# A change to a kernel

A Trainium2 kernel in Tile. Each change is traced through the code before it is run; then its result is given, and at the end why.

## The inputs

From the reference program:

~~~python
D_MODEL = 1024
BATCH = 1
SEQ = 256
DEPTH = 1
CHUNK = 64
EPS = 1e-6
D_CONV = D_MODEL
CONV_K = 31
SSM_EXPAND = 2
D_INNER = SSM_EXPAND * D_MODEL
SSM_HEADDIM = 64
SSM_HEADS = D_INNER // SSM_HEADDIM
SSM_GROUPS = 4
SSM_HPG = SSM_HEADS // SSM_GROUPS
SSM_STATE = 128
SSM_CONV_K = 4
N_BRANCHES = 2
IN_GLU = 2 * D_CONV
IN_Z = D_INNER
IN_XBC = D_INNER + 2 * SSM_GROUPS * SSM_STATE
IN_DT = SSM_HEADS
IN_GATE = N_BRANCHES * D_MODEL
D_IN_PROJ = IN_GLU + IN_Z + IN_XBC + IN_DT + IN_GATE
MOE_GROUPS = 8
MOE_EXPERTS_PER_GROUP = 8
N_EXPERTS = MOE_GROUPS * MOE_EXPERTS_PER_GROUP
MOE_TOP_K = 2
D_FF_EXPERT = D_MODEL // 2
MOE_BLOCK = 128
DEPTH_2 = 2
MLA_HEADS = 8
MLA_NOPE = 64
MLA_ROPE = 32
MLA_QK = MLA_NOPE + MLA_ROPE
MLA_V = 64
MLA_Q_RANK = 384
MLA_KV_RANK = 256
ROPE_BASE = 10000.0
Q_BLOCK = 128
GLA_HEADS = 4
GLA_DK = 64
GLA_DV = 128
GLA_GATE_RANK = 16
GLA_TAU = 16.0
GLA_CHUNK = 64
S5_CH = 512
S5_GROUP = 16
S5_GROUPS = S5_CH // S5_GROUP
S5_STATE = 64
def setup_inputs(seed=0):
    out = dict(first_inputs(seed))
    for name, value in second_inputs(seed + 1).items():
        if name != "x":
            out[name + "_2"] = value
    return out
def setup_inputs(seed=0):
    import zlib
    import numpy as np
    out = dict(_drawn_inputs(seed))
    spreads = {}
    factors = {'norm1_g': 7.474,
     'cv_dw_b': 8.0,
     'cv_ln_g': 8.0,
     'cv_ln_b': 8.0,
     'ssm_conv_b': 8.0,
     'd_skip': 99.575,
     'ssm_norm_g': 8.0,
     'b_grp': 8.0,
     'b_er': 7.026,
     'norm1_g_2': 2.864,
     'mla_q_norm_g_2': 8.0,
     'mla_kv_norm_g_2': 8.0,
     'mla_q_head_g_2': 8.0,
     'mla_k_head_g_2': 8.0,
     'gla_b_gate_2': 2.951,
     'gla_out_g_2': 5.898,
     's5_lam_re_2': 64.0,
     's5_lam_im_2': 16.573,
     's5_b_re_2': 31.744,
     's5_b_im_2': 31.768,
     's5_c_re_2': 32.36,
     's5_c_im_2': 32.544,
     's5_log_dt_2': 21.202,
     's5_b_glu_2': 58.622,
     'gate_b_2': 8.0,
     'norm2_g_2': 4.143}
    for name, (base, spread) in spreads.items():
        noise = np.random.default_rng([zlib.crc32(name.encode()), seed]).standard_normal(out[name].shape)
        drawn = base * np.exp(spread * noise) if base else spread * noise
        out[name] = jnp.asarray(drawn.astype(out[name].dtype))
    for name, factor in factors.items():
        out[name] = (out[name] * factor).astype(out[name].dtype)
    return out
~~~

## The kernel

This version passes the check below. Parts that the changes do not touch are left out, as marked.

~~~python
import heapq
import math
from contextlib import ExitStack
import numpy as np
import concourse.bass as bass
import concourse.tile as tile
import concourse.bacc as bacc
from concourse import mybir
F32 = mybir.dt.float32
F32R = mybir.dt.float32r
I32 = mybir.dt.int32
AF = mybir.ActivationFunctionType
OP = mybir.AluOpType
# ... lines 14 to 20 left out
OF_CELL = [k for k in range(NCHUNK) for _ in range(CHUNKS[k] // CELL)]
# ... lines 22 to 31 left out
    def rearrange(self, *a, **k):
        return Bank(self.v, self.ap.rearrange(*a, **k))
    def to_broadcast(self, s):
        return Bank(self.v, self.ap.to_broadcast(s))
    def bitcast(self, d):
        return Bank(self.v, self.ap.bitcast(d))
# ... lines 38 to 83 left out
class Pool:
    def __init__(self, flow, bufs=1):
        self.flow, self.bufs, self.rings = flow, bufs, {}
# ... lines 87 to 90 left out
    def tile(self, shape, dtype=F32, name=None, tag=None, bufs=None):
        n = 1
        for s in shape[1:]:
            n *= s
        tag = tag or name
        r = self.rings.get(tag)
        if r is None:
            r = self.rings[tag] = [n, [self.flow.alloc(n, dtype is F32R) for _ in range(bufs or self.bufs)], 0]
        assert n <= r[0], (tag, n, r[0])
        off = r[1][r[2] % len(r[1])]
        r[2] += 1
        return self.flow.view(off, shape, dtype)
    def close(self):
        for n, offs, _ in self.rings.values():
            for o in offs:
                self.flow.free(o, n)
        self.rings = {}
class Flow:
    def __init__(self, tc, ctx):
# ... lines 110 to 118 left out
        self.kinds = [[] for _ in range(NCHUNK)]
# ... lines 120 to 124 left out
        self.V = Engine(self, "DVE", nc.vector)
        self.S = Engine(self, "ACT", nc.scalar)
        self.G = Engine(self, "POOL", nc.gpsimd)
        self.T = Engine(self, "PE", nc.tensor)
        self.D = Engine(self, "SP", nc.sync)
# ... lines 130 to 134 left out
        self.base = 0
# ... lines 136 to 147 left out
    def reset(self):
# ... lines 149 to 151 left out
        self.r = [[] for _ in range(n)]
# ... lines 153 to 184 left out
    def turn_over(self, k, rounded):
# ... lines 186 to 188 left out
        self.kinds[k].append(F32R if rounded else F32)
# ... lines 190 to 207 left out
    def pool(self, bufs=1):
        p = Pool(self, bufs)
        return p
# ... lines 211 to 250 left out
    def record(self, alts, a, k):
# ... lines 252 to 257 left out
        if self.fused is not None and self.fused.alts:
            o, i = self.fused, len(self.ops) - 1
            o.more.append((alts, a, k))
# ... lines 261 to 277 left out
        self.ops.append(o)
# ... lines 279 to 281 left out
    def touch_all(self, i, o, a, k):
        reads, writes = [], []
        for j, x in enumerate(a):
            if isinstance(x, (Bank, bass.AP)):
                (writes if j == 0 else reads).append(x)
        for n, x in k.items():
            if isinstance(x, (Bank, bass.AP)):
                (writes if n in ("accum_out", "out") else reads).append(x)
# ... lines 290 to 293 left out
    def touch(self, i, o, x, write, deps):
        if isinstance(x, Bank):
# ... lines 296 to 299 left out
            if v.writer is None:
                assert write
                o.claims.append(v)
# ... lines 303 to 307 left out
            else:
                v.readers.append(i)
            return
        t = x.tensor
        if t is not self.At and t.name != self.At.name:
            if t.name in self.dram or write:
# ... lines 314 to 317 left out
                if write:
                    self.dram.setdefault(n, []).append(i)
# ... lines 320 to 330 left out
        for c in cells:
            self.last[c >> 1] = self.base + i
        for c in cells:
# ... lines 334 to 340 left out
            elif not self.const[c >> 1]:
                R[c].append(i)
# ... lines 343 to 351 left out
    def cost1(self, eng, op, a, k):
# ... lines 353 to 364 left out
        if eng == "DVE":
# ... lines 366 to 371 left out
            if op == "scalar_tensor_tensor":
                return 69 + 1.04 * n + (60 if not isinstance(a[2], (int, float)) else 0)
            return 69 + 1.04 * n
        if eng == "ACT":
            p = sum(isinstance(k.get(x), bass.AP) for x in ("scale", "bias"))
# ... lines 377 to 408 left out
    def flush(self):
        ops = self.ops
        N = len(ops)
        succ = [[] for _ in range(N)]
        ndep = [0] * N
        for i, o in enumerate(ops):
            ndep[i] = len(o.deps)
            for d in o.deps:
                succ[d].append(i)
        engines = ("PE", "DVE", "ACT", "POOL", "SP")
        free = dict.fromkeys(engines, 0.0)
# ... lines 420 to 429 left out
        for i, o in enumerate(ops):
            for v in o.claims:
                q = (o.prio, v.tag)
                queue.setdefault(q, []).append(i)
                turn[q] = held[q] = 0
        load = dict.fromkeys(engines, 0.0)
        base = {"PE": 9, "*": 0}
        def key(o, i, e):
            p = rank.get(o.prio, base)
# ... lines 439 to 457 left out
        while left:
            best, bt = None, float("inf")
# ... lines 460 to 468 left out
            if best is None:
                bad = [j for j in range(N) if ops[j].done is None][:10]
                for w, q in waiting.items():
                    print(w, [(j, ops[j].alts, ops[j].prio) for j, _ in q][:6])
# ... lines 473 to 487 left out
            while re:
# ... lines 489 to 492 left out
                if len(o.alts) > 1:
                    mine = bt + costs[i][e] + (self.bias if e == "DVE" else 0)
                    other, x = min((max(free[x], bt) + load[x] + extra[x] + costs[i][x] + (self.bias if x == "DVE" else
                                                                                             0), x)
                                   for x, _ in o.alts if x != e)
                    if mine > other + 1e-6:
                        extra[x] += costs[i][x]
                        later.append((kk, i, r))
                        continue
                ok = True
                for v in o.claims:
                    if v.bank is None:
                        q = (o.prio, v.tag)
                        if queue[q][turn[q]] != i or held[q] >= self.caps.get(o.prio, 8):
                            blocked.setdefault(q, []).append((i, e))
# ... lines 508 to 511 left out
                        if not s:
# ... lines 513 to 515 left out
                            else:
                                waiting.setdefault(v.tag, []).append((i, e))
# ... lines 518 to 530 left out
            if pick is None:
                if later:
                    nx = []
                    for kk, i, r in later:
                        t = min(max(free[x], bt) + costs[i][x] for x, _ in ops[i].alts if x != e)
# ... lines 536 to 578 left out
            order.append(pick)
# ... lines 580 to 593 left out
        self.base += N
        self.reset()
T = 256
D = 1024
# ... lines 598 to 605 left out
def setup(K):
    F = K.F
    c = F.constant
    jp = c([128, 128], I32)
    F.G.iota(jp, pattern=[[1, 128]], base=0, channel_multiplier=-1)
    K.ident, K.tri_le, K.tri_gt, K.ones = (c([128, 128]) for _ in range(4))
    F.V.tensor_scalar(K.ident, jp, 0.0, None, op0=OP.is_equal)
    F.V.tensor_scalar(K.tri_le, jp, 0.0, None, op0=OP.is_ge)
    F.V.tensor_scalar(K.tri_gt, jp, 0.0, None, op0=OP.is_lt)
# ... lines 615 to 619 left out
def load_params(K, specs, eng=None):
    F = K.F
    out = {}
    P = F.pool(1)
    for name, ap in specs:
        n = ap.shape[0]
        cols = out[name] = F.constant([128, n])
        for k in range(0, n, 128):
            m = min(n - k, 128)
            t = P.tile([128, 128], F32, tag=f"{name}{k}")
            (eng or F.D).dma_start(t[:m, :], ap[k:k + m, :])
# ... lines 631 to 643 left out
def pair(pool, n, tag, bufs=None):
    return (Stack(pool, n, tag + "h", F32R, bufs), Stack(pool, n, tag + "l", F32R, bufs))
def split_to(K, x, hi, lo, scale=None):
    F = K.F
    if scale is None:
        F.S.copy(hi, x)
        F.VG.tensor_tensor(lo, x, hi.bitcast(F32), op=OP.subtract)
    else:
        F.S.activation(hi, x, AF.Copy, scale=scale)
        F.V.scalar_tensor_tensor(lo, x, scale, hi.bitcast(F32), op0=OP.mult, op1=OP.subtract)
def split(K, w, n):
    hi = K.spl.tile([128, n], F32R, tag="hi")
    lo = K.spl.tile([128, n], F32R, tag="lo")
    sh = list(w.shape[1:])
    if len(sh) == 2:
        hi, lo = (x.rearrange("p (a b) -> p a b", a=sh[0]) for x in (hi, lo))
    split_to(K, w, hi, lo)
    return hi, lo
class Weights:
    def __init__(self, K, src):
        kt, n = src.shape[0] // 128, src.shape[1]
        self.per = max(1, min(kt, 1024 // n))
        if self.per > 4:
            self.per -= self.per % 4
        self.tiles = []
        for k in range(0, kt, self.per):
            m = min(self.per, kt - k)
            t = K.wp.tile([128, m, n], F32, tag="w")
            K.F.D.dma_start(t, src[k * 128:(k + m) * 128].rearrange("(t p) n -> p t n", p=128))
            self.tiles.append(t)
    def part(self, k, m, c):
        return self.tiles[k // self.per][:, k % self.per:k % self.per + m, c]
    def step(self, cols):
        return max(1, min(512 // cols, self.per))
# ... lines 678 to 684 left out
def fm_tiles(K, w, KT, c0, cols, x, out, kx=0, start=True, stop=True, late=False):
# ... lines 686 to 688 left out
    for b in range(0, KT, step):
        m = min(step, KT - b)
        wh, wl = split(K, w.part(b, m, slice(c0, c0 + cols)), m * cols)
        for i in range(m):
            kt = b + i
            first, last = start and kt == 0, stop and kt == KT - 1
            if late:
                mm(out, wh[:, i, :], x[0](kx + kt), start=first, stop=False, skip_group_check=True)
                mm(out, wl[:, i, :], x[0](kx + kt), start=False, stop=False, skip_group_check=True)
                rest.append((wh[:, i, :], x[1](kx + kt), last))
            else:
                mm3(K, out, (wh[:, i, :], wl[:, i, :]), (x[0](kx + kt), x[1](kx + kt)), first, last)
    for l, r, last in rest:
        mm(out, l, r, start=False, stop=last, skip_group_check=True)
def tm_tiles(K, w, KT, n, x, p, k0=0, c0=0):
    step = w.step(n)
    for k in range(0, KT, step):
        m = min(step, KT - k)
        wh, wl = split(K, w.part(k, m, slice(c0, c0 + n)), m * n)
        for i in range(m):
            kt = k + i
            for hh in range(2):
                tk = slice(hh * 128, hh * 128 + 128)
                mm3(K, p[:, hh * n:(hh + 1) * n], (x[0](k0 + kt)[:, tk], x[1](k0 + kt)[:, tk]),
                    (wh[:, i, :], wl[:, i, :]), kt == 0 and hh == 0, kt == KT - 1)
def rsqrt(K, pool, v, shape, out):
    V = K.F.V
# ... lines 716 to 718 left out
    V.tensor_scalar(i, v.bitcast(I32), 1, None, op0=OP.logical_shift_right)
    V.tensor_scalar(out.bitcast(I32), i, -1.0, 1597463007.0, op0=OP.mult, op1=OP.add)
    V.tensor_scalar(a, v, -0.5, None, op0=OP.mult)
    for _ in range(3):
        V.tensor_tensor(t, out, out, op=OP.mult)
        V.tensor_tensor(t, t, a, op=OP.mult)
        V.scalar_tensor_tensor(out, t, 1.5, out, op0=OP.add, op1=OP.mult)
class Stats:
    def __init__(self, K, n, pool, group=4, bufs=3):
        self.K, self.n, self.pool, self.i, self.group, self.bufs = K, n, pool, 0, group, bufs
        self.p = K.F.psum("t")
        self.acc = self.sq = None
    def add(self, x, scale=1.0, square=True):
        F = self.K.F
        two = len(x.shape) == 3
        if square:
            if two or self.i % 2 == 0:
                self.sq = self.pool.tile([128, 2, T], F32, tag="sq", bufs=self.bufs)
            F.S.activation(self.sq if two else self.sq[:, self.i % 2], x, AF.Square, scale=scale)
# ... lines 738 to 756 left out
        for hh in range(2):
# ... lines 758 to 765 left out
    F = K.F
    p = F.psum("t")
    for hh in range(2):
        F.T.matmul(p[:, hh * 128:(hh + 1) * 128], bc(r[:, hh:hh + 1], [128, 128]), K.ident, start=True, stop=True)
    F.V.tensor_copy(out, p[:, :T])
def softplus_neg_abs(K, x, shape, pool):
    F = K.F
    V = F.V
    e, s, q = (pool.tile(shape, F32, tag="sp" + c) for c in "esq")
    F.S.activation(e, x, AF.Abs)
    F.S.activation(e, e, AF.Exp, scale=-1.0)
    V.tensor_scalar(s, e, 2.0, None, op0=OP.add)
    V.reciprocal(s, s)
    V.tensor_tensor(s, s, e, op=OP.mult)
    V.tensor_tensor(e, s, s, op=OP.mult)
# ... lines 781 to 783 left out
    V.scalar_tensor_tensor(q, q, 2.0, s, op0=OP.add, op1=OP.mult)
    return q
def block2_params(K, a, eng=None):
    F = K.F
    c = F.constant
    V = F.V
    K.P2 = load_params(K, [(n, rows(a[n + "_2"])) for n in (
        "norm1_g", "mla_q_norm_g", "mla_kv_norm_g", "gla_b_gate", "gla_out_g", "s5_b_glu", "gate_b", "norm2_g")]
        + [("s5_d", a["s5_d_2"].rearrange("l (t g) i -> (l t) (g i)", g=8)),
           ("lam_re", a["s5_lam_re_2"].rearrange("l (j g) p -> (l j) (g p)", g=2)),
           ("lam_im", a["s5_lam_im_2"].rearrange("l (j g) p -> (l j) (g p)", g=2))], eng)
    eng = eng or F.D
    for n, s in (("gate_b", 0.5), ("gla_out_g", 0.5), ("s5_b_glu", 0.5)):
        V.tensor_scalar(K.P2[n], K.P2[n], s, None, op0=OP.mult)
    K.hg = c([128, 2, 2, 96])
# ... lines 799 to 801 left out
    K.rope = c([128, 2, 2, 16])
    eng.dma_start(K.rope, a["rope"].rearrange("(h p) c f -> p h c f", p=128))
    K.wgate = c([16, 2, 256])
    eng.dma_start(K.wgate, a["gla_w_gate_2"].rearrange("l k n -> k l n"))
    K.ldt = c([128, 64])
    s = a["s5_log_dt_2"]
    eng.dma_start(K.ldt, bass.AP(tensor=s.tensor, offset=s.offset, ap=[[0, 128], [1, 64]]))
    K.cmask = c([128, T])
    V.memset(K.cmask, 1.0)
    V.memset(K.cmask[:, 0::64], 0.0)
    K.negm2 = c([128, 128])
# ... lines 813 to 827 left out
def s5_setup(K):
    F = K.F
    P = K.s5 = F.pool(1)
    K.tab = [[P.tile([128, 8, TB], F32, tag=f"{n}{i}") for i in range(2)] for n in ("tabc", "tabs")]
    K.LC = P.tile([128, 2, 16, 32], F32, tag="LC")
    K.Z = [P.tile([128, 2, 128], F32, tag=f"Z{i}") for i in range(2)]
    K.LB = P.tile([128, 4, 256], F32, tag="LB")
    K.rot = P.tile([128, 2, 16], F32, tag="rot")
    K.sb = P.tile([128, 2, 16, 16], F32, tag="sb")
    K.s5c = [P.tile([128, 16], F32, tag=f"s5c{i}") for i in range(14)]
    F.G.memset(K.LC, 0.0)
    for z in (*K.Z, K.LB):
        F.G.memset(z, 0.0)
def exp_exact(K, x, pool):
    F = K.F
    V = F.V
# ... lines 844 to 850 left out
    F.S.activation(t, r, AF.Tanh, scale=0.5)
    V.tensor_scalar(r, t, -1.0, 1.0, op0=OP.mult, op1=OP.add)
    V.reciprocal(r, r)
    V.scalar_tensor_tensor(x, t, 1.0, r, op0=OP.add, op1=OP.mult)
    for k in range(2):
        V.tensor_scalar(p, n, -126.0, None, op0=OP.max)
        V.tensor_tensor(n, n, p, op=OP.subtract)
        V.tensor_scalar(p, p, 127.0, None, op0=OP.add)
        V.tensor_copy(ni, p)
        V.tensor_scalar(ni, ni, 23, None, op0=OP.logical_shift_left)
        V.tensor_tensor(x, x, ni.bitcast(F32), op=OP.mult)
def s5_prep(K, a, l, eng=None):
    F = K.F
    V = F.V
    st = F.pool(1)
    for i, n in enumerate(("s5_b_re_2", "s5_b_im_2")):
        s = a[n]
        (eng or F.D).dma_start(K.sb[:, i], bass.AP(tensor=s.tensor, offset=s.offset + l * 32768,
                                          ap=[[16, 128], [2048, 16], [1, 16]]))
    cn = st.tile([128, 2, 4, 2, 64], F32, tag="cn")
    for i, n in enumerate(("s5_c_re_2", "s5_c_im_2")):
        s = a[n]
        (eng or F.D).dma_start(cn[:, i, :, 0, :], bass.AP(tensor=s.tensor, offset=s.offset + l * 32768,
# ... lines 874 to 882 left out
    V.tensor_tensor(zr, lr, stp, op=OP.mult)
    V.tensor_tensor(zi, li, stp, op=OP.mult)
# ... lines 885 to 888 left out
    for k in range(NP):
        V.tensor_scalar(ph[:, k], zi, float(2 ** k), None, op0=OP.mult)
# ... lines 891 to 897 left out
    V.tensor_tensor(pn, ph, pn, op=OP.max)
    V.tensor_scalar(pn, pn, -1.0, math.pi / 2, op0=OP.mult, op1=OP.add)
    F.S.activation(e1, zr, AF.Tanh, scale=0.5)
    F.S.activation(pows[:, :, 1, :], ph, AF.Sin)
    F.S.activation(pows[:, :, 0, :], pn, AF.Sin)
    F.S.activation(sn, zi, AF.Sin, scale=0.5)
    V.tensor_scalar(t0, e1, -1.0, 1.0, op0=OP.mult, op1=OP.add)
    V.reciprocal(t0, t0)
    V.scalar_tensor_tensor(e1, e1, 2.0, t0, op0=OP.mult, op1=OP.mult)
    V.tensor_scalar(mag, e1, 1.0, None, op0=OP.add)
    V.scalar_tensor_tensor(cs, sn, -2.0, sn, op0=OP.mult, op1=OP.mult)
    V.tensor_copy(sn, pows[:, 0, 1, :])
    V.tensor_tensor(nr, mag, cs, op=OP.mult)
    V.tensor_tensor(nr, nr, e1, op=OP.add)
    V.tensor_tensor(ni, mag, sn, op=OP.mult)
    V.tensor_tensor(t0, lr, lr, op=OP.mult)
    V.tensor_tensor(t1, li, li, op=OP.mult)
    V.tensor_tensor(t0, t0, t1, op=OP.add)
    V.reciprocal(t0, t0)
    V.tensor_tensor(kr, nr, lr, op=OP.mult)
    V.tensor_tensor(t1, ni, li, op=OP.mult)
    V.tensor_tensor(kr, kr, t1, op=OP.add)
    V.tensor_tensor(kr, kr, t0, op=OP.mult)
    V.tensor_tensor(ki, ni, lr, op=OP.mult)
    V.tensor_tensor(t1, nr, li, op=OP.mult)
    V.tensor_tensor(ki, ki, t1, op=OP.subtract)
    V.tensor_tensor(ki, ki, t0, op=OP.mult)
    K.mag = mag
    for i in range(2):
        C, S = K.tab[0][i], K.tab[1][i]
# ... lines 928 to 948 left out
        V.tensor_tensor(o[0], cr, krb, op=OP.mult)
        V.tensor_tensor(tt[sl], ci, kib, op=OP.mult)
        V.tensor_tensor(o[0], o[0], tt[sl], op=OP.subtract)
        V.tensor_tensor(o[1], cr, kib, op=OP.mult)
        V.tensor_tensor(tt[sl], ci, krb, op=OP.mult)
        V.tensor_tensor(o[1], o[1], tt[sl], op=OP.add)
        V.tensor_scalar(o[1], o[1], -1.0, None, op0=OP.mult)
    st.close()
def s5_scan(K, l, su):
    F = K.F
    V = F.V
    w = F.pool(2)
    for t in range(4):
        py = F.psum("ty")
        Z = K.Z[t % 2]
        for g in range(2):
            sl = slice(64 * g, 64 * g + 64)
            for i in range(2):
                F.G.tensor_copy(Z[sl, i].rearrange("p (j g c) -> p j g c", g=2, c=16)[:, :, g, :],
# ... lines 968 to 978 left out
        for jm in range(4):
# ... lines 980 to 989 left out
            xs.append(x)
# ... lines 991 to 1021 left out
def s5_gelu(K, yv, yp, w):
    F = K.F
    for t in range(4):
        y = yv(t)
        g = w.tile([128, T], F32, tag="LB")
        F.VG.tensor_tensor(g, y, y, op=OP.mult)
        F.VG.tensor_scalar(g, g, 0.044715, 1.0, op0=OP.mult, op1=OP.add)
        F.VG.tensor_tensor(g, g, y, op=OP.mult)
        F.S.activation(g, g, AF.Tanh, scale=math.sqrt(2.0 / math.pi))
        F.V.scalar_tensor_tensor(y, g, 1.0, y, op0=OP.add, op1=OP.mult)
        split_to(K, y, yp[0](t), yp[1](t))
def s5_gate(K, a, l, yv, yp, oc, w):
    F = K.F
    for t2 in range(2):
# ... lines 1036 to 1039 left out
        for i in range(2):
            t = 2 * t2 + i
            th = w.tile([128, T], F32, tag="LB")
            F.S.activation(th, p[:, i * T:(i + 1) * T], AF.Tanh, scale=0.25,
# ... lines 1044 to 1048 left out
def gla(K, a, l, hn, rs, rt, ob):
    F = K.F
    V, S = F.V, F.S
# ... lines 1052 to 1057 left out
    F.lane = "gla"
# ... lines 1059 to 1061 left out
    for t in (qz, kz, AT):
        F.G.memset(t, 0.0)
    F.lane = "main"
# ... lines 1065 to 1069 left out
    F.lane = "gla"
# ... lines 1071 to 1077 left out
    V.scalar_tensor_tensor(x, x, 0.0, sp, op0=OP.min, op1=OP.subtract)
# ... lines 1079 to 1087 left out
    F.VG.tensor_tensor(ebr, eb, rs2, op=OP.mult)
    enb = x
    S.activation(enb, b, AF.Exp, scale=-1.0)
# ... lines 1091 to 1094 left out
    F.lane = "main"
# ... lines 1096 to 1101 left out
    F.lane = "gla"
    kt = w.tile([128, 2, T], F32, tag="spe")
    ke = w.tile([128, 2, T], F32, tag="sps")
    F.VG.tensor_tensor(kt, kr, enb, op=OP.mult)
    F.VG.tensor_tensor(ke, kr, b, op=OP.mult)
    F.lane = "main"
# ... lines 1108 to 1114 left out
    F.lane = "gla"
# ... lines 1116 to 1118 left out
    F.lane = "main"
    gv = w.tile([128, 2, 512], F32, tag="gv")
    for n in range(2):
# ... lines 1122 to 1124 left out
        for hh in range(2):
            S.activation(gv[:, hh, n * 256:(n + 1) * 256], p[:, hh * 256:(hh + 1) * 256], AF.Copy,
                         scale=rt[:, hh:hh + 1])
    F.lane = "gla"
    p = F.psum("t")
    for hh in range(2):
# ... lines 1131 to 1136 left out
    for hh in range(2):
        for h in range(4):
            with F.fuse():
                for cp in range(2):
                    c = 2 * hh + cp
                    F.T.matmul(p[64 * cp:64 * cp + 64, (hh * 4 + h) * 64:(hh * 4 + h) * 64 + 64],
                               kt[:, h // 2, c * 64:(c + 1) * 64], qz[:, h // 2, h % 2, c * 64:(c + 1) * 64],
# ... lines 1144 to 1184 left out
        for hh in range(2):
# ... lines 1186 to 1201 left out
    for n in range(2):
        F.lane = "main"
# ... lines 1204 to 1210 left out
        F.lane = "gla"
        S.activation(th, rv, AF.Tanh, scale=0.5)
        V.scalar_tensor_tensor(th, th, 1.0, rv, op0=OP.add, op1=OP.mult)
        ov = o[:, 2 * n:2 * n + 2, :]
        F.VG.tensor_tensor(ov, ov, th, op=OP.mult)
        split_to(K, ov, ob[0].two(n), ob[1].two(n))
    w.close()
    F.lane = "main"
def head_norm(K, q, g, l):
    F = K.F
    V = F.V
# ... lines 1222 to 1240 left out
        F.VG.tensor_tensor(a[0], x1, c, op=OP.mult)
        F.VG.tensor_tensor(a[1], x2, sn, op=OP.mult)
        F.VG.tensor_tensor(a[2], x1, sn, op=OP.mult)
        F.VG.tensor_tensor(a[3], x2, c, op=OP.mult)
        F.VG.tensor_tensor(x1, a[0], a[1], op=OP.subtract)
        F.VG.tensor_tensor(x2, a[2], a[3], op=OP.add)
    w.close()
def mla_in(K, a, l, hn, rs, w):
# ... lines 1249 to 1257 left out
    for n, (c0, cn) in enumerate(((0, 256), (256, 256), (512, 160))):
# ... lines 1259 to 1264 left out
        for i in range(2):
            t = 2 * n + i
            if t < 5:
# ... lines 1268 to 1270 left out
                split_to(K, c, qn[0](t), qn[1](t), g[t])
# ... lines 1272 to 1279 left out
def mla_attend(K, a, l, qn, rq, kpT, oa, w0):
# ... lines 1281 to 1287 left out
    for n in range(3):
# ... lines 1289 to 1291 left out
        for hh in range(2):
            S.activation(qf[hh][:, n * 256:(n + 1) * 256], p[:, hh * 256:(hh + 1) * 256], AF.Copy,
                         scale=rq[:, 0, hh:hh + 1])
    wk = wload(K, a["mla_w_ukv_2"][l])
    for n in range(4):
        p = F.psum("mm")
        tm_tiles(K, wk, 2, 256, qn, p, k0=3, c0=n * 256)
        pv = p.rearrange("p (a h d) -> p a h d", a=2, h=2)
        for hh in range(2):
            s = rq[:, 1, hh:hh + 1]
            S.activation(k[hh][:, 2 * n:2 * n + 2, 0:64], pv[:, hh, :, 0:64], AF.Copy, scale=s)
            S.activation(v[hh][:, 2 * n:2 * n + 2, :], pv[:, hh, :, 64:128], AF.Copy, scale=s)
# ... lines 1304 to 1313 left out
    for t in range(4):
        pTs, xT = [], []
        for n, x in (("q", q), ("k", k)):
# ... lines 1317 to 1320 left out
            xT.append(w.tile([96, 2, T], F32, tag=n + "T", bufs=2))
            F.S.copy(xT[-1], p[:96].rearrange("p (a b) -> p a b", a=2))
        for h in (2 * t, 2 * t + 1):
# ... lines 1324 to 1335 left out
            for i, (o0, o1) in enumerate(((0, 128), (128, 384))):
                S.activation(pe[:, o0:o1], p[:, o0:o1], AF.Exp, scale=sc, bias=m[:, i:i + 1], accum_out=s[:, i:i + 1])
# ... lines 1338 to 1345 left out
            pTs.append(pT)
# ... lines 1347 to 1357 left out
def gates(K, a, l, br, hn, rs, gt):
    F = K.F
    for q in range(4):
# ... lines 1361 to 1367 left out
        for i in range(2):
            c = 24 * l + 8 * br + 2 * q + i
            F.S.activation(g[:, i, :], g[:, i, :], AF.Tanh, scale=0.5,
                           bias=K.P2["gate_b"][:, c:c + 1])
def branch(K, src, o, gt, m, first, out=None):
    F = K.F
    for q in range(4):
# ... lines 1375 to 1385 left out
        if out is not None:
            split_to(K, mv, out[0].two(q), out[1].two(q))
def block2_start(K):
# ... lines 1389 to 1395 left out
    for t in range(8):
        split_to(K, K.h(t), hn[0](t), hn[1](t), K.P2["norm1_g"][:, t:t + 1])
        st.add(K.h(t))
    st.rstd(D, rt)
# ... lines 1400 to 1409 left out
def block2(K, a, out, hn, rt, rs):
# ... lines 1411 to 1415 left out
    for l in range(2):
# ... lines 1417 to 1460 left out
        for q in range(4):
# ... lines 1462 to 1467 left out
            for t in (2 * q, 2 * q + 1):
                split_to(K, x(t), h2[0](t), h2[1](t), P["norm2_g"][:, 8 * l + t:8 * l + t + 1])
# ... lines 1470 to 1474 left out
        st.rstd(D, r2)
# ... lines 1476 to 1484 left out
        else:
            F.lane = "low"
            xt = [B.tile([128, D], F32, tag=f"xt{hh}") for hh in range(2)]
# ... lines 1488 to 1494 left out
        acc = [F.psum("acc") for _ in range(4)]
        fs = {}
        def ff1(c):
            f = fs[c] = pair(B, 8, "f", 2)
            for q in range(4):
# ... lines 1500 to 1506 left out
                split_to(K, r.rearrange("p (a b) -> p a b", a=2), f[0].two(q), f[1].two(q))
        def ff2(c):
            f = fs.pop(c)
            for bs in ((0, 1),) if l == 0 or c < 3 else ((0,), (1,)):
                for q in range(4):
                    c0, cols = bs[0] * 512, 512 * len(bs)
                    w = wload(K, a["w_ff2_2"][l][c * 1024 + q * 256:c * 1024 + (q + 1) * 256, c0:c0 + cols])
                    for i in range(2):
                        kt = 2 * q + i
                        first, last = c == 0 and kt == 0, c == 3 and kt == 7
                        for b in bs:
                            wh, wl = split(K, w.part(i, 1, slice(b * 512 - c0, b * 512 - c0 + 512))[:, 0], 512)
                            if l == 0:
                                for ot in range(4 * b, 4 * b + 4):
                                    cs = slice((ot % 4) * 128, (ot % 4) * 128 + 128)
                                    mm3(K, acc[ot // 2][:, (ot % 2) * T:(ot % 2 + 1) * T], (wh[:, cs], wl[:, cs]),
                                        (f[0](kt), f[1](kt)), first and ot % 2 == 0, last)
                            else:
                                for hh in range(2):
                                    tk = slice(hh * 128, hh * 128 + 128)
                                    mm3(K, acc[2 * hh + b], (f[0](kt)[:, tk], f[1](kt)[:, tk]), (wh, wl), first, last)
# ... lines 1528 to 1532 left out
        if l == 0:
# ... lines 1534 to 1538 left out
            for i in range(4):
# ... lines 1540 to 1544 left out
                for t in (2 * i, 2 * i + 1):
                    split_to(K, x(t), hn[0](t), hn[1](t), P["norm1_g"][:, 8 + t:9 + t])
# ... lines 1547 to 1550 left out
            st.rstd(D, rt)
# ... lines 1552 to 1554 left out
        else:
            for b in range(2):
                for hh in range(2):
                    xv = xt[hh][:, b * 512:(b + 1) * 512]
                    V.scalar_tensor_tensor(xv, acc[2 * hh + b], r2[:, hh:hh + 1], xv, op0=OP.mult, op1=OP.add)
                    F.D.dma_start(out[0, hh * 128:(hh + 1) * 128, b * 512:(b + 1) * 512], xv)
# ... lines 1561 to 1565 left out
def params0(K, a):
# ... lines 1567 to 1570 left out
    F.S.activation(K.scT, P["c"], AF.Tanh, scale=0.5)
    V.scalar_tensor_tensor(K.scT, K.scT, 1.0, P["c"], op0=OP.add, op1=OP.mult)
    V.tensor_scalar(K.scT, K.scT, 0.5, None, op0=OP.mult)
def params1(K, a):
# ... lines 1575 to 1578 left out
        ("ssm_conv_b", rows(a["ssm_conv_b"])), ("ssm_norm_g", rows(a["ssm_norm_g"])),
        ("norm2_g", rows(a["norm2_g"])), ("final_g", rows(a["final_g"])),
        ("ssm_conv_w", rows(a["ssm_conv_w"][0])), ("cv_dw_w", rows(a["cv_dw_w"][0])),
    ], F.G))
    P = K.P1
    c = F.constant
    V.tensor_scalar(P["cv_dw_w"], P["cv_dw_w"], 0.5, None, op0=OP.mult)
    hrow = c([128, 3, 32])
    for i, n in enumerate(("dt_bias", "a_log", "d_skip")):
        s = a[n]
        F.G.dma_start(hrow[:, i, :], bass.AP(tensor=s.tensor, offset=s.offset, ap=[[0, 128], [1, 32]]))
    K.hrow = hrow
    K.Dfm = c([128, 16])
    for i in range(2):
        V.tensor_scalar(K.Dfm[64 * i:64 * i + 64, :], hrow[64 * i:64 * i + 64, 2, i::2], 0.5, None, op0=OP.mult)
    K.na = c([128, 32])
    F.S.activation(K.na, hrow[:, 1, :], AF.Exp)
    V.tensor_scalar(K.na, K.na, -1.0, None, op0=OP.mult)
def moe_consts(K, a):
    F = K.F
    c = F.constant
    K.w8 = c([128, 2, 8])
# ... lines 1601 to 1608 stand in the diff
    F.G.dma_start(K.wr[:, :, 0:8], a["w_grp"][0].rearrange("(t p) n -> p t n", p=128))
    F.G.dma_start(K.wr[:, :, 8:72], a["w_er"][0].rearrange("(t p) n -> p t n", p=128))
    K.crow = c([128, 72])
    for s, o, n in ((a["b_grp"], 0, 8), (a["b_er"], 8, 64)):
        F.G.dma_start(K.crow[:, o:o + n], bass.AP(tensor=s.tensor, offset=s.offset, ap=[[0, 128], [1, n]]))
class Modulation:
    def __init__(self, K, w_ada, first, n=2, perm=(), load=wload):
        self.K, self.w_ada, self.first, self.n, self.perm, self.load, self.kt = K, w_ada, first, n, perm, load, 0
        self.p = K.F.psum("t")
        self.steps = 4 * n
    def step(self):
        K, F, kt, n = self.K, self.K.F, self.kt, self.n
        at = [(kt, 0), (kt, 1)] if n == 2 else [(kt, 0), (kt + 1, 0)]
        w = [self.load(K, self.w_ada[k * 128:(k + 1) * 128, (self.first + v) * 1024:(self.first + v + 1) * 1024])
             for k, v in at]
        with F.fuse():
            for j in range(4):
                k = at[j // 2][0]
                F.T.matmul(self.p[32 * j:32 * j + 32, :], bc(K.scT[:, k:k + 1], [128, 32]),
                           w[j // 2].part(0, 1, slice(j % 2 * 512, j % 2 * 512 + 512))[:, 0],
                           start=kt == 0, stop=kt + 3 - n == 8)
        self.kt += 3 - n
# ... lines 1631 to 1658 left out
def permuted(K, vec, out):
    K.F.G.dma_start(out, vec.rearrange("(p k) -> p k", k=8))
def block1_mixer(K, a):
    F = K.F
    V, S, G = F.V, F.S, F.G
# ... lines 1664 to 1671 left out
    xt = [X.tile([128, D], tag=f"xt{i}") for i in range(2)]
    for i in range(2):
        F.D.dma_start(xt[i], a["x"][0, i * 128:(i + 1) * 128, :])
# ... lines 1675 to 1678 left out
    for i in range(2):
        sq = X.tile([128, D], tag="sq")
        S.activation(sq, xt[i], AF.Square, accum_out=ss[:, i:i + 1])
    V.tensor_scalar(ss, ss, 1.0 / D, EPS, op0=OP.mult, op1=OP.add)
# ... lines 1683 to 1700 left out
    for _ in range(8):
# ... lines 1702 to 1722 left out
    for q in range(4):
# ... lines 1724 to 1726 left out
        for i in range(2):
# ... lines 1728 to 1732 left out
            u.append(ut)
            G.memset(ut[:, 0:30], 0.0)
            th = W.tile([128, T], tag="th")
            S.activation(th, p[:, T:], AF.Tanh, scale=0.5)
# ... lines 1737 to 1740 left out
    for t in range(8):
        S.activation(uc(t), u[t][:, 0:T], AF.Identity, scale=cw[:, t:t + 1], bias=P["cv_dw_b"][:, t:t + 1])
# ... lines 1743 to 1764 left out
    ads = [SD.tile([128, 2, 32], F32R, tag="ad" + n) for n in "hl"]
    split_to(K, ad, *ads)
# ... lines 1767 to 1777 left out
    XP = [F.pool(1) for _ in range(5)]
# ... lines 1779 to 1781 left out
    for q in range(12):
# ... lines 1783 to 1788 left out
        raw = [W.tile([128, 3 + T], tag="raw", bufs=6) for _ in ts]
        for i in range(2):
            G.memset(raw[i][:, 0:3], 0.0)
            S.copy(raw[i][:, 3:], p[:, i * T:(i + 1) * T])
        F.lane = "xbc"
        for i, t in enumerate(ts):
            v = W.tile([128, T], tag="cv", bufs=4)
            S.activation(v, raw[i][:, 0:T], AF.Identity, scale=scw[:, t:t + 1], bias=cb[:, t:t + 1])
# ... lines 1797 to 1800 left out
            S.activation(th, v, AF.Tanh, scale=0.5)
# ... lines 1802 to 1810 left out
    K.sh2p, K.A2p, g2n = (F.constant([128, 8]) for _ in range(3))
# ... lines 1812 to 1814 left out
    for q in range(8):
# ... lines 1816 to 1819 left out
        S.activation(gt.two(q), p.rearrange("p (a b) -> p a b", a=2), AF.Tanh, scale=0.5)
# ... lines 1821 to 1833 left out
    m4 = Modulation(K, w_ada, 4, 1, ((4, K.A2p),))
    for g in range(4):
        st = None
        Q = F.pool(2)
        for q in range(2):
# ... lines 1839 to 1847 left out
            S.activation(th, p, AF.Tanh, scale=0.5)
# ... lines 1849 to 1860 left out
        ys.append(pair(YP, 4, f"y{g}"))
        for t in range(4 * g, 4 * g + 4):
            F.VG.tensor_tensor(xs[t], xs[t], rs, op=OP.mult)
            split_to(K, xs[t], ys[g][0](t - 4 * g), ys[g][1](t - 4 * g), P["ssm_norm_g"][:, t:t + 1])
# ... lines 1865 to 1884 left out
    V.scalar_tensor_tensor(K.A2p, K.A2p, 1.0, bp[:, 1], op0=OP.add, op1=OP.add)
    V.tensor_tensor(K.A2p, K.A2p, g2n, op=OP.mult)
# ... lines 1887 to 1890 left out
    for kt in range(8):
        F.T.matmul(p[:, :72], bc(K.mod[:, 24 + kt:25 + kt], [128, 128]), K.wr[:, kt, :], start=kt == 0, stop=kt == 7)
    V.tensor_tensor(K.crow, K.crow, p[:, :72], op=OP.add)
    for kt in range(8):
        V.tensor_scalar(K.wr[:, kt, :], K.wr[:, kt, :], A2[:, kt:kt + 1], None, op0=OP.mult)
# ... lines 1896 to 1898 left out
    for q in range(4):
# ... lines 1900 to 1908 left out
        split_to(K, m, mg[0].two(q), mg[1].two(q))
    GP.close()
    YP.close()
    K.htmp = F.pool(1)
    K.htm = [K.htmp.tile([128, D], tag=f"htm{i}") for i in range(2)]
# ... lines 1914 to 1916 left out
    for q in range(4):
# ... lines 1918 to 1938 left out
        for hh in range(2):
            S.copy(K.htm[hh][:, q * 256:(q + 1) * 256], p[:, hh * 256:(hh + 1) * 256])
    F.lane = "norm"
    K.rt2 = F.constant([128, 2])
    st.rstd(D, K.rt2)
# ... lines 1944 to 1946 left out
def layer_norm_silu(K, uc, un, P):
# ... lines 1948 to 1955 left out
    V.tensor_scalar(rt, st.p[:, 0:2], 1.0 / D, None, op0=OP.mult)
# ... lines 1957 to 1963 left out
    st.rstd(D, rt)
    as_row(K, rt, rs)
    for t in range(8):
# ... lines 1967 to 1969 left out
        S.activation(th, uc(t), AF.Tanh, scale=0.5)
        V.scalar_tensor_tensor(uc(t), th, 1.0, uc(t), op0=OP.add, op1=OP.mult)
        split_to(K, uc(t), un[0](t), un[1](t), 0.5)
    W.close()
def ssd_group(K, g, xs, ad, ads, tri, sd, SD):
# ... lines 1975 to 2002 left out
    for hh in range(2):
# ... lines 2004 to 2015 left out
        M.append(E)
# ... lines 2017 to 2041 left out
def one_hot(K, t, idx, oh):
    K.F.V.tensor_tensor(oh, t, bc(idx[:, :, None], [128, 2, 8]), op=OP.is_equal)
# ... lines 2044 to 2052 left out
def routing(K):
# ... lines 2054 to 2058 left out
    for hh in range(2):
        V.scalar_tensor_tensor(lg[:, hh], K.plg[:, hh * 72:hh * 72 + 72], K.rt2[:, hh:hh + 1], K.crow,
# ... lines 2061 to 2075 left out
    for hh in range(2):
        V.scalar_tensor_tensor(both[:, hh], t[:, hh], li[:, 1, hh:hh + 1], oe[:, 0, hh], op0=OP.is_equal, op1=OP.add)
# ... lines 2078 to 2130 left out
    return rest
def dest_rows(K):
    F = K.F
    p = F.psum("t")
    for c in range(2):
        for hh in range(2):
            F.T.matmul(p[:, c * T + hh * 128:c * T + hh * 128 + 128], bc(K.dest[:, c, hh:hh + 1], [128, 128]), K.ident,
                       start=True, stop=True)
    F.V.tensor_copy(K.drow.rearrange("p a b -> p (a b)"), p)
def destinations(K, r0, rows_too=True):
    F = K.F
    V = F.V
    v = K.mo.tile([128, 2, 2], tag="dv", bufs=1)
    if r0 == 0:
        V.tensor_scalar(v, K.rk, 64.0, 1.0e6, op0=OP.is_ge, op1=OP.mult)
        V.tensor_tensor(K.dest, K.rk, K.eg, op=OP.add)
        V.tensor_tensor(K.dest, K.dest, v, op=OP.add)
    else:
        V.tensor_scalar(v, K.rk, float(r0 + 64), None, op0=OP.is_lt)
        V.scalar_tensor_tensor(v, K.rk, float(r0), v, op0=OP.is_ge, op1=OP.mult)
        V.scalar_tensor_tensor(K.dest, K.rk, float(1 - r0), K.eg, op0=OP.add, op1=OP.add)
        V.tensor_tensor(K.dest, K.dest, v, op=OP.mult)
# ... lines 2153 to 2175 stand in the diff
    pp = [F.psum("mm"), F.psum("mm")]
    for p, ww in zip(pp, (w1, w3)):
        for kt in range(8):
# ... lines 2179 to 2186 stand in the diff
    F.V.tensor_tensor(s, s, pp[1], op=OP.mult)
    pt = F.psum("t")
    for q in range(4):
        F.T.transpose(pt[:, q * 128:(q + 1) * 128], s[:, q::4], K.ident)
    hT = K.mo.tile([128, 4, 128], tag="hT", bufs=1)
    F.V.tensor_copy(hT.rearrange("p a b -> p (a b)"), pt)
    F.lane = "main"
    py = [F.psum("long"), F.psum("long")]
    for q in range(4):
        rhs = [w2(c, q) for c in range(2)]
        for n in range(2):
            with F.fuse():
                for c in range(2):
                    F.T.matmul(py[n][64 * c:64 * c + 64, :], hT[:, q, 64 * c:64 * c + 64],
                               rhs[c][:, n * 512:(n + 1) * 512], start=q == 0, stop=q == 3)
    F.lane = "post"
    for n in range(2):
        F.S.copy(y[:, n * 512:(n + 1) * 512], py[n])
def combine(K, y, slot):
    F = K.F
    V = F.V
    S = K.mo.tile([128, 2, T], tag="S")
    for c in range(2):
        V.scalar_tensor_tensor(S[:, c], K.drow[:, c], slot, K.wrow[:, c], op0=OP.is_equal, op1=OP.mult)
    F.VG.tensor_tensor(S[:, 0], S[:, 0], S[:, 1], op=OP.add)
    for f in range(4):
        p = F.psum("t")
        for i in range(2):
            ft = 2 * f + i
            F.T.matmul(p[:, i * T:(i + 1) * T], y[:, ft * 128:(ft + 1) * 128], S[:, 0], start=True, stop=True)
        for i in range(2):
            ft = 2 * f + i
            V.scalar_tensor_tensor(K.h(ft), p[:, i * T:(i + 1) * T], K.mod[:, 40 + ft:41 + ft], K.h(ft),
                                   op0=OP.mult, op1=OP.add)
NSLOT = 36
NPREP = 12
WPA, SPA, WPC, SPC = 8, 6, 4, 5
def moe(K, a):
    F = K.F
    nc, tc = F.nc, F.tc
    V = F.V
    P = K.P1
    MX = F.pool(1)
    K.rt = MX
    K.mo = F.pool(2)
    K.dest = MX.tile([128, 2, 2], tag="dest")
    K.drow = MX.tile([128, 2, T], tag="drow")
    cntr, slot = (MX.tile([128, 1], tag=n) for n in ("cntr", "slot"))
    slots = F.pool(NSLOT)
    order = [(e, m, i, c) for e in range(0, 64, 2) for m in ("w1", "w3", "w2") for i in range(4) for c in range(2)]
    got = {}
    def part(e, m, c, i):
        if (e, m, c, i) not in got:
            assert order[len(got)] == (e, m, i, c)
            t = got[e, m, c, i] = slots.tile([128, 1024], tag="w")
            F.D.dma_start(t, a[m][0, e + c].rearrange("(p k) f -> p (k f)", p=128)[:, i * 1024:(i + 1) * 1024])
        return got[e, m, c, i]
    def load_to(n):
        while len(got) < n:
            e, m, i, c = order[len(got)]
            part(e, m, c, i)
    def pair_weights(e):
        def up(m):
            return lambda c, kt: part(e, m, c, kt // 2)[:, (kt % 2) * 512:(kt % 2 + 1) * 512]
        return up("w1"), up("w3"), lambda c, q: part(e, "w2", c, q)
    F.lane = "main"
    class InSlot:
        def __init__(self, K, src):
            self.t = slots.tile([128, 1024], tag="w")
            F.hold = None
            F.D.dma_start(self.t, src)
            F.hold = K.mixed
        def part(self, k, m, c):
            return self.t[:, None, c]
    m5 = Modulation(K, a["w_ada"][0], 5, 1, load=InSlot)
    for _ in range(m5.steps):
        m5.step()
    F.hold = None
# ... lines 2265 to 2279 stand in the diff
                for r0 in (64, 128, 192):
# ... lines 2281 to 2287 stand in the diff
                        if (m, c, i) not in have:
                            t = b3[2 if c else 0 if m == "w2" else 1]
                            v = a[m][0, bass.ds(e + c, 1)].rearrange("o (p k) f -> p (o k f)", p=128)
                            F.D.dma_start(t, v[:, i * 1024:(i + 1) * 1024])
                            have[m, c, i] = t
# ... lines 2293 to 2299 stand in the diff
            destinations(K, 0)
# ... lines 2301 to 2316 stand in the diff
                F.lane = "post"
            combine(K, y, K.slotid[:, 2 * g + i:2 * g + i + 1])
            if g == 0 and i == 1:
                load_to(48 + NSLOT)
                yield "flush"
                overflow()
            if g == 12 and i == 1:
                slots.close()
                slots = F.pool(NSLOT - NPREP)
                F.lane = "low"
                block2_params(K, a, F.G)
                s5_setup(K)
                s5_prep(K, a, 0, F.G)
                F.lane = "post"
# ... lines 2331 to 2337 stand in the diff
    rs, r1s = (rst.tile([128, T], tag=n) for n in ("rs", "r1s"))
    gg = rst.tile([128, 8], tag="gg")
    V.tensor_tensor(gg, P["final_g"], K.P2["norm1_g"][:, 0:8], op=OP.mult)
    cols = rst.tile([128, 8, 2], tag="cols")
    V.memset(cols[:, :, 0], 1.0)
    V.tensor_tensor(cols[:, :, 1], P["final_g"], P["final_g"], op=OP.mult)
    hn = pair(rst, 8, "hn")
    N = F.pool(3)
    h = K.h
    p = F.psum("t")
    for t in range(8):
        split_to(K, h(t), hn[0](t), hn[1](t), gg[:, t:t + 1])
        sq = N.tile([128, T], tag="sq")
        F.S.activation(sq, h(t), AF.Square)
        for hh in range(2):
            F.T.matmul(p[:, 2 * hh:2 * hh + 2], sq[:, hh * 128:(hh + 1) * 128], cols[:, t],
                       start=t == 0 and hh == 0, stop=t == 7, skip_group_check=True)
    MX.close()
    v4 = N.tile([128, 2, 2], tag="v4", bufs=1)
    V.tensor_scalar(v4.rearrange("p a b -> p (a b)"), p[:, 0:4], 1.0 / D, None, op0=OP.mult)
    V.tensor_scalar(v4[:, :, 0], v4[:, :, 0], EPS, None, op0=OP.add)
    V.scalar_tensor_tensor(v4[:, :, 1], v4[:, :, 0], EPS, v4[:, :, 1], op0=OP.mult, op1=OP.add)
    rsqrt(K, N, v4.rearrange("p a b -> p (a b)"), [128, 4], r4.rearrange("p a b -> p (a b)"))
# ... lines 2361 to 2393 left out
_INS = ['x', 'c', 'w_ada', 'b_ada', 'norm1_g', 'w_in', 'cv_dw_w', 'cv_dw_b', 'cv_ln_g', 'cv_ln_b', 'w_cv_out',
        'ssm_conv_w', 'ssm_conv_b', 'dt_bias', 'a_log', 'd_skip', 'ssm_norm_g', 'w_ssm_out', 'w_mix_out', 'norm2_g',
        'w_grp', 'b_grp', 'w_er', 'b_er', 'w1', 'w3', 'w2', 'final_g', 'norm1_g_2', 'w_in_2', 'mla_q_norm_g_2',
# ... lines 2397 to 2400 left out
def kernel(**inputs):
# ... lines 2402 to 2411 left out
    out = nc.dram_tensor("out_0_dram", (1, T, D), F32, kind="ExternalOutput").ap()
# ... lines 2413 to 2416 left out
~~~

## The check

Each version is built for the chip and then run in the instruction-level simulator with its race detector on. The run must end, and the outputs must be finite and agree with the reference within bounds. A version can fail by a data race, a semaphore race, a deadlock, NaN or inf, wrong values, a read of memory that it has not written, or a refusal by the build. The simulator fills memory that was never written with NaN and refuses most reads of bytes that still belong to an earlier tile. Tile gives a tile its slot at its first write; tiles of one tag take their slots in the order in which the code first writes them, while other ready work may be reordered; a deadlock over slots is found when the kernel is built. The race detector takes semaphore waits and drains, with what follows from them, as order. Queue order serves between TensorE's matmuls and transposes, except in the row-tile case below; on another engine it does not order a compute instruction's write after an earlier compute instruction's read, whatever the distance. It also counts as data races, when nothing orders them, two engines on one PSUM bank and 32-partition quadrant, reads included; two matmuls from different row tiles of one tiling mode into one bank and quadrant; and two Pool instructions in which different Q7 cores both read or both write the same 16 partitions, the cores being counted from each operand's start partition. A wait on an engine's compute instruction covers its earlier compute instructions. Most reads of SBUF or PSUM bytes last written under another tensor's name are refused, padding included.

## Change 1, to the kernel above

~~~diff
--- before.py
+++ after.py
@@ -1601,8 +1601,8 @@
     F.G.iota(K.w8, pattern=[[0, 2], [-1, 8]], base=8, channel_multiplier=0, allow_small_or_imprecise_dtypes=True)
     K.slotid = c([128, 32])
     F.G.iota(K.slotid, pattern=[[128, 32]], base=0, channel_multiplier=1, allow_small_or_imprecise_dtypes=True)
-    K.iota128 = c([128, 128])
-    F.G.iota(K.iota128, pattern=[[1, 128]], base=0, channel_multiplier=0, allow_small_or_imprecise_dtypes=True)
+    K.iota = c([128, 256])
+    F.G.iota(K.iota, pattern=[[1, 256]], base=0, channel_multiplier=0, allow_small_or_imprecise_dtypes=True)
     K.tri_lt = c([128, 128])
     F.V.tensor_tensor(K.tri_lt, K.tri_le, K.ident, op=OP.subtract)
     K.wr = c([128, 8, 72])
@@ -2153,23 +2153,26 @@
         V.tensor_scalar(K.dest, K.dest, -1.0, None, op0=OP.add)
     if rows_too:
         dest_rows(K)
-def gather(K, dsh, xg):
-    F = K.F
-    oh = K.mo.tile([128, 2, 128], tag="oh")
+def gather(K, dsh, xg, n):
+    F = K.F
+    oh = K.mo.tile([128, 2, 256], F32R, tag="oh")[:, :, :n]
     for hh in range(2):
-        F.V.tensor_scalar(oh[:, hh], K.iota128, dsh[:, 0, hh:hh + 1], None, op0=OP.is_equal)
-        F.V.scalar_tensor_tensor(oh[:, hh], K.iota128, dsh[:, 1, hh:hh + 1], oh[:, hh], op0=OP.is_equal, op1=OP.add)
-    for k4 in range(2):
+        o = oh[:, hh]
+        F.V.tensor_scalar(o, K.iota[:, :n], dsh[:, 0, hh:hh + 1], None, op0=OP.is_equal)
+        F.V.scalar_tensor_tensor(o, K.iota[:, :n], dsh[:, 1, hh:hh + 1], o.bitcast(F32), op0=OP.is_equal, op1=OP.add)
+    per = 512 // n
+    for k0 in range(0, 8, per):
         p = F.psum("t")
-        for i in range(4):
-            kt = 4 * k4 + i
+        for i in range(per):
             for hh in range(2):
-                F.T.matmul(p[:, i * 128:(i + 1) * 128], K.htm[hh][:, kt::8], oh[:, hh], start=hh == 0, stop=hh == 1)
-        for i in range(4):
-            kt = 4 * k4 + i
-            F.S.activation(xg[:, kt], p[:, i * 128:(i + 1) * 128], AF.Identity, scale=K.A2p[:, kt:kt + 1],
+                for part in range(2):
+                    F.T.matmul(p[:, i * n:(i + 1) * n], K.htp[hh][part][:, k0 + i, :], oh[:, hh],
+                               start=hh == 0 and part == 0, stop=hh == 1 and part == 1)
+        for i in range(per):
+            kt = k0 + i
+            F.S.activation(xg[kt // 4][:, kt % 4, :], p[:, i * n:(i + 1) * n], AF.Identity, scale=K.A2p[:, kt:kt + 1],
                            bias=K.sh2p[:, kt:kt + 1])
-def experts(K, xg, w, y):
+def experts(K, xg, s0, w, y):
     F = K.F
     w1, w3, w2 = w
     F.lane = "main"
@@ -2179,8 +2182,8 @@
             rhs = [ww(c, kt) for c in range(2)]
             with F.fuse():
                 for c in range(2):
-                    F.T.matmul(p[64 * c:64 * c + 64, :], xg[:, kt, 64 * c:64 * c + 64], rhs[c],
-                               start=kt == 0, stop=kt == 7)
+                    F.T.matmul(p[64 * c:64 * c + 64, :], xg[kt // 4][:, kt % 4, s0 + 64 * c:s0 + 64 * c + 64],
+                               rhs[c], start=kt == 0, stop=kt == 7)
     F.lane = "post"
     s = K.mo.tile([128, 512], tag="s", bufs=1)
     F.S.activation(s, pp[0], AF.Silu)
@@ -2265,15 +2268,20 @@
     m5.finish()
     load_to(NSLOT - 8)
     F.lane = "norm"
+    K.htp = []
+    TP = F.pool(1)
     for hh in range(2):
-        F.S.activation(K.htm[hh], K.htm[hh], AF.Copy, scale=K.rt2[:, hh:hh + 1])
+        hi, lo = (TP.tile([128, 8, 128], F32R, tag=f"htp{n}{hh}") for n in "hl")
+        split_to(K, K.htm[hh].rearrange("t (p k) -> t k p", k=8), hi, lo, K.rt2[:, hh:hh + 1])
+        K.htp.append((hi, lo))
+    K.htmp.close()
     rest = routing(K)
     def overflow():
         F.direct = True
         V.memset(cntr, 0.0)
         rv = nc.values_load(F.place(K.mxi[0:1, 0:1], None), min_val=0, max_val=512)
         b3 = [K.mo.tile([128, D], tag="xy", bufs=3) for _ in range(3)]
-        xo = b3[0].rearrange("p (k s) -> p k s", k=8)
+        xo = [b3[0][:, i:i + 512].rearrange("p (k s) -> p k s", k=4) for i in (0, 512)]
         with tc.If(rv > 64):
             with tc.For_i(0, 64, 2) as e:
                 y = b3[1]
@@ -2281,7 +2289,7 @@
                     destinations(K, r0)
                     dsh = K.mo.tile([128, 2, 2], tag="dsh")
                     V.tensor_scalar(dsh, K.dest, cntr, None, op0=OP.subtract)
-                    gather(K, dsh, xo)
+                    gather(K, dsh, xo, 128)
                     V.tensor_tensor(slot, K.slotid[:, 0:1], cntr, op=OP.add)
                     have = {}
                     def part(m, c, i):
@@ -2293,7 +2301,7 @@
                         return have[m, c, i]
                     def up(m):
                         return lambda c, kt: part(m, c, kt // 2)[:, (kt % 2) * 512:(kt % 2 + 1) * 512]
-                    experts(K, xo, (up("w1"), up("w3"),
+                    experts(K, xo, 0, (up("w1"), up("w3"),
                                     lambda c, q: part("w2", c, q)), y)
                     combine(K, y, slot)
                 V.tensor_scalar(cntr, cntr, 128.0, None, op0=OP.add)
@@ -2301,16 +2309,16 @@
         F.direct = False
     for g in range(16):
         F.lane = "post"
+        dsh = K.dest
+        if g:
+            dsh = K.mo.tile([128, 2, 2], tag="dsh")
+            V.tensor_scalar(dsh, K.dest, float(-256 * g), None, op0=OP.add)
+        xg = [K.mo.tile([128, 4, 256], tag="xy", bufs=3) for _ in range(2)]
+        gather(K, dsh, xg, 256)
         for i in range(2):
-            dsh = K.dest
-            if g or i:
-                dsh = K.mo.tile([128, 2, 2], tag="dsh")
-                V.tensor_scalar(dsh, K.dest, float(-256 * g - 128 * i), None, op0=OP.add)
-            xg = K.mo.tile([128, 8, 128], tag="xy", bufs=3)
-            gather(K, dsh, xg)
             w = pair_weights(4 * g + 2 * i)
-            y = K.mo.tile([128, D], tag="xy", bufs=3)
-            experts(K, xg, w, y)
+            y = K.mo.tile([128, D], tag="y", bufs=2)
+            experts(K, xg, 128 * i, w, y)
             if rest:
                 F.lane = "norm"
                 rest = rest()
@@ -2331,7 +2339,7 @@
     F.lane = "norm"
     slots.close()
     K.mo.close()
-    K.htmp.close()
+    TP.close()
     K.wp, K.spl = F.pool(WPC), F.pool(SPC)
     rst = K.rst = F.pool(1)
     r4 = rst.tile([128, 2, 2], tag="r4")
~~~

### Trace

1. The diff, hunk by hunk.
 - `moe_consts`: the constant `K.iota128` [128,128] becomes `K.iota` [128,256], written by one Pool iota.
 - `gather`: `oh` becomes F32R [128,2,256] sliced to n. The stationary operand moves from `K.htm` to `K.htp` hi/lo. PSUM tag "t" is written at width n, and `xg` is a list of two.
 - `experts`: new arguments, and the stationary slice is `xg[kt // 4][:, kt % 4, s0+64c ...]`.
 - `moe` head: `TP` holds four F32R tiles [128,8,128]. `split_to` fills them and `K.htmp` closes.
 - `overflow`: `xo` is two slices of `b3[0]`, with n=128 and s0=0.
 - Main loop: one gather per g into two "xy" tiles. `y` gets its own tag "y" with bufs=2.
 - Tail: `TP.close()` replaces `K.htmp.close()`.

2. Layout of the split. Does `rearrange("t (p k) -> t k p", k=8)` pick the columns of `K.htm[hh][:, kt::8]`? Column p*8+k lands at [k,p], and `kt::8` takes columns kt, kt+8, ..., 8*127+kt. For kt=0, 3 and 7 the two sets agree. Output partition p keeps its meaning, so `K.A2p[:, kt:kt+1]` still fits.

3. Writers of `htp`. `split_to` takes the scale branch: ACT writes hi with Copy and scale `rt2`, then DVE writes lo = x*scale - hi. All 8*128 elements of each are written before a gather reads them. The old in-place scaling is gone, but its factor is now in both halves. `K.htmp.close()` comes after the split in program order, and `Flow.touch` records reads per cell for reuse; its exact lines are left out.

4. One-hot. Are the two writes complete and under the right name? With n=256 `tensor_scalar` writes o over 256 columns from `K.iota[:, :256]`, then `scalar_tensor_tensor` reads `o.bitcast(F32)`, the form `split_to` uses. For g=0, `dsh` is `K.dest`; for g=7 it is dest-1792; for g=15 it is dest-3840. Each covers slots 256g to 256g+255. Values 0 and 1 survive F32R exactly, and overflowed rows at 1e6 match nothing.

5. Gather accumulation. n=256 gives per=2 and k0=0,2,4,6. Each i issues four matmuls (hh, part) with start on the first and stop on the last. The start for i=1 clears the bank's written bits but not its data, as the Trainium skill's PSUM page states; the i=0 group has already ended, so its sums stay. n=128 gives per=4 and k0=0,4. Widths i*n+n reach 512, exactly one bank. All are full 128-row matmuls in queue order.

6. Expert indices. `xg[0]` gets kt 0..3 and `xg[1]` gets kt 4..7, each [128,4,256]. i=0 reads columns 0..127 and i=1 reads 128..255. The last trip, kt=7, c=1, s0=128, reads 192..255 of `xg[1][:,3]`. `combine` uses `slotid` column 2g+i, which is base 256g+128i. They agree.

7. Rings. At g=0 "xy" gives slots 0 and 1; `overflow` then takes 2, 0, 1 after a flush, when both `xg` are dead. `xo` views `b3[0]` as 0:512 and 512:1024, each 4*128, and both are fully written. `part` reuses `b3[0]` only for w2, after the up matmuls read `xo`. The "dsh" ring is now first created inside `overflow`, since g=0 no longer makes one; the direct-mode allocation lines are left out.

8. Space: does the growth fit? It is per partition.
 - `TP`: 4 tiles * 1024 * 4 = 16384, against 8192 returned by `htmp`.
 - "y": 2 * 4096 = 8192 new, while "xy" keeps 3 slots.
 - "oh": 2 * 256 * 4 * 2 bufs = 4096, was 2048.
 - `iota`: 1024, was 512.
 - Net growth is 8192 + 8192 + 2048 + 512 = 18944 bytes, with `NSLOT = 36` unchanged.

9. Sum alive during g=0, in bytes.
 - `slots` 36*4096 = 147456; with `TP` it is 163840.
 - The residual `K.h`, 8 tiles of 256 fp32, is 8192, giving 172032.
 - `K.mo`: oh 4096, xy 12288, y 8192, s 2048, hT 2048, S 4096 = 32768, giving 204800.
 - `drow` 2048, and `wrow`, read as [128,2,T], 2048, giving 208896.
 - Among the constants printed: jp 512, ident/tri_le/tri_gt/ones 2048, tri_lt 512, iota 1024, wr 2304, crow 288, and P1 columns near 432*4 = 1728, a low estimate, together 8416. This gives 217312.
 - Routing temporaries, `mod`, `hrow` and cntr are on top.

10. The limit. The Trainium skill's SBUF page gives 224 KiB active and about 208 KiB usable once the DMA descriptor scratch is reserved. The kernel issues Pool DMAs (`F.G.dma_start`), which use that scratch. 217312 exceeds it by about 4,500 before the omitted items. The same sum before the change is 198368, which leaves about 14,500 under the limit, less than the 18944 of growth. The arena's size (`CHUNKS`) is left out, so a smaller scratch cannot be excluded.

11. Does a pool close early enough to help? `slots` shrinks by `NPREP` only at g==12, after `TP`, "y" and "oh" already exist. `htmp` is already counted as freed. Nothing printed returns space sooner.

12. Weighing. The data path, indices, PSUM groups and ring reuse all close. The riskiest new accesses are the `htp` reads, whose writer is `split_to`. The remaining fault is space: rings are allocated at build time through `flow.alloc`, so a shortage would stop the build on every schedule. The forecast is a refusal for lack of SBUF, tempered by the unseen arena size.

Verdict before the run: the build refuses it (chance of passing: 42 in 100).

### Result

The version was refused by the build.

~~~text
MemoryError: no room for 1024; free 3600
  line 2397, in model: next(steps)
  line 2316, in moe: xg = [K.mo.tile([128, 4, 256], tag="xy", bufs=3) for _ in range(2)]
  line 98, in tile: r = self.rings[tag] = [n, [self.flow.alloc(n, dtype is F32R) for _ in range(bufs or self.bufs)], 0]
  line 178, in alloc: raise MemoryError(f"no room for {n}; free {int((~self.used).sum()) * CELL}")
~~~

## Trying a fix

Steps 8 to 10 found it. The ring "xy" asks the arena for blocks of 1024 elements at g=0, with 3600 elements free in all, likely scattered. "y", "oh", "s", "hT" and "S" still need 5120. `NSLOT = 36` must give back more than the 4736 elements of growth.

~~~diff
--- before.py
+++ after.py
@@ -2222,5 +2222,5 @@
             V.scalar_tensor_tensor(K.h(ft), p[:, i * T:(i + 1) * T], K.mod[:, 40 + ft:41 + ft], K.h(ft),
                                    op0=OP.mult, op1=OP.add)
-NSLOT = 36
+NSLOT = 28
 NPREP = 12
 WPA, SPA, WPC, SPC = 8, 6, 4, 5
~~~

Eight fewer slots return 8192 elements against 4736 of growth, also after g=12, where 16 slots remain. Prefetch stays legal: 8 `InSlot` tiles plus 20 loads fill the ring, and later parts load in `order`. The main risk is space split between F32 and F32R chunks, whose allocation lines are left out; the "dsh" ring first made inside `overflow` is a smaller one. The margin of 3456 elements favours a pass. Chance of passing: 72 in 100.

The patched version passed the check.

The run confirms that eight fewer slots let the build finish and the check pass; the patched version was not run on a chip. The shortage is cured, and the change stays whole. It gives up weight prefetch depth, 28 slots instead of 36 and 16 instead of 24 after `g == 12`. "must give back more than the 4736" is too strong: any room left before the change lowers it. "likely scattered" was a guess at left-out lines.

## Why change 1 failed

`Pool.tile` creates all buffers of a ring at its first request through `flow.alloc`, so each ring has to find its room beside the rings still alive. The rule comes from the code and the message. Free elements in total do not promise room for one block; whether position or chunk kind barred it rests on left-out lines. The 3600 free elements were also fewer than the 5120 that "y", "oh", "s", "hT" and "S" would still ask for, and nothing printed gives room back before them. Before the change an "xy" ring of the same size fitted beside 36 slots: `K.htm` held 2048 elements where the tiles of `TP` hold 4096, and the iota constant took 128 elements instead of 256.

On a chip. The build refuses this version, so no program exists and nothing reaches a chip.

The trace in hindsight. The forecast was right. Steps 8 to 10 decided it: the growth of 18944 bytes recounts correctly, and 217312 is above the limit of about 208 KiB.

Step 9 rested partly on left-out lines: the P1 columns "near 432*4", `K.h` and `wrow`. Step 10 named the unseen `CHUNKS`. The result settles that doubt only so far: the arena had no room, but its size stays unseen. It also places the stop at the first "xy" ring, before "oh", "y", "s", "hT" and "S" were requested, a point that the trace did not work out. The sum of 217312 includes the 20480 bytes of those five, so it is the need over all of g=0 and not what was held at the stop. The trace did not consider fragmentation or chunk kinds, which the 3600 free elements bring in. The patched version passed with nothing but `NSLOT` changed, which fits the finding that space was the fault and bears out the steps that found the data path sound.

To carry over. When a change adds or widens pool tiles, or splits one tag into two, add up at each ring's first request all the rings then alive, large ones such as `NSLOT = 36` included, against the arena, and remember that free space in total may not hold one contiguous buffer.
